# A change to a kernel

A Trainium2 kernel in Tile. Each change is traced through the code before it is run; then its result is given, and at the end why.

## The inputs

From the reference program:

~~~python
D_MODEL = 1024
BATCH = 1
SEQ = 512
DEPTH = 1
GM_W = 512
GM_GROUPS = 4
GM_CHUNK = 128
ML_H = 4
ML_DH = 128
ML_W = ML_H * ML_DH
ML_CHUNK = 64
CONV_K = 4
NSA_H = 8
NSA_G = 2
NSA_R = NSA_H // NSA_G
NSA_DH = 64
NSA_W = NSA_H * NSA_DH
NSA_KV = NSA_G * NSA_DH
NSA_NB = 3
CMP_BLOCK = 32
CMP_STRIDE = 16
SEL_BLOCK = 64
TOP_N = 8
WINDOW = 512
NSA_QC = 32
N_BRANCH = 3
D_FF = 4 * D_MODEL
EPS = 1e-6
NEG = -1e30
BIG = 1e4
F32 = jnp.float32
SPLIT_SIZES = (GM_W, GM_W, ML_W, ML_W, ML_W, ML_W, ML_H, ML_H, NSA_W, NSA_KV, NSA_KV, NSA_KV, NSA_KV, NSA_KV, NSA_KV, NSA_H * NSA_NB, D_MODEL, D_MODEL, D_MODEL)
P_TOTAL = sum(SPLIT_SIZES)
kernel_name = 'hybrid_gmlp_mlstm_nsa_block'
_first_inputs = setup_inputs
_narrow_inputs = setup_inputs
~~~

The reference program's inputs, by name, type and shape:

~~~text
x: float32 [1, 512, 1024]
c: float32 [1, 1024]
g_norm1: float32 [1, 1024]
g_norm2: float32 [1, 1024]
w_ada: float32 [1, 1024, 6144]
b_ada: float32 [1, 6144]
w_in: float32 [1, 1024, 7456]
gm_ln_g: float32 [1, 512]
gm_ln_b: float32 [1, 512]
gm_ws: float32 [1, 4, 128, 128]
gm_bs: float32 [1, 4, 128]
ml_conv_w: float32 [1, 4, 1024]
ml_conv_b: float32 [1, 1024]
ml_gate_b: float32 [1, 8]
ml_norm_g: float32 [1, 512]
nsa_pe_k: float32 [1, 32, 64]
nsa_pe_v: float32 [1, 32, 64]
nsa_phi_k1: float32 [1, 2048, 64]
nsa_phi_k2: float32 [1, 64, 64]
nsa_phi_v1: float32 [1, 2048, 64]
nsa_phi_v2: float32 [1, 64, 64]
w_up_a: float32 [1, 512, 1024]
w_up_b: float32 [1, 512, 1024]
w_up_c: float32 [1, 512, 1024]
w_out: float32 [1, 1024, 1024]
w_mlp1: float32 [1, 1024, 4096]
w_mlp2: float32 [1, 4096, 1024]
g_final: float32 [1024]
~~~

## The kernel

This version passes the check below. Parts that the changes do not touch are left out, as marked.

~~~python
from contextlib import ExitStack
import concourse.bass as bass
import concourse.tile as tile
from concourse import mybir
from concourse.masks import make_identity
from concourse._compat import with_exitstack
F32 = mybir.dt.float32
F32R = mybir.dt.float32r
AF = mybir.ActivationFunctionType
ALU = mybir.AluOpType
AX = mybir.AxisListType
P = 128
S = 512
D = 1024
KD = D // P
NT = S // P
FF = 4096
NF = FF // P
EPS = 1e-6
NEG = -1e33
GELU_C = 0.7978845608028654
GELU_A = 0.044715
ML_SCALE = 128.0 ** -0.5
SPLIT_SB = (0,1,2,3)
SLOPES = [2.0 ** (-(h + 1)) for h in range(8)]
V_C, V_G1, V_G2, V_SH1, V_SC1, V_SH2, V_SC2, V_CB, V_CW, V_PEK, V_PEV, V_LNG, V_LNB, V_NG, V_N = (
    0, 8, 16, 24, 32, 40, 48, 56, 64, 96, 128, 160, 164, 168, 172)
R_GB, R_BS = 0, 8
ZT_NKC, ZT_NVC, ZT_GU, ZT_MQK, ZT_SIG = 0, 1, 2, 6, 14
def boff(tb):
    return tb * (tb + 1) // 2 * P
def doff(sb):
    return [0, 512, 896, 1152][sb]
@with_exitstack
def trunk_kernel(ctx: ExitStack, tc: tile.TileContext, x, vecs, rows, late_rows, ada1, w_ada,
                 w_early, w_zt, w_tok, w_small, phi1, phi2, ws_t, w_up, w_out, w_m1, w_m2, out):
    nc = tc.nc
    V, A, G, T = nc.vector, nc.scalar, nc.gpsimd, nc.tensor
    const = ctx.enter_context(tc.tile_pool(name="const", bufs=1))
    stream = ctx.enter_context(tc.tile_pool(name="stream", bufs=2))
    small = ctx.enter_context(tc.tile_pool(name="small", bufs=2))
    psum = ctx.enter_context(tc.tile_pool(name="psum", bufs=2, space=bass.MemoryType.PSUM))
    work = ctx.enter_context(tc.tile_pool(name="work", bufs=1))
    nsa_scope, first_scope, win_scope, gm_scope, ml_scope = [ExitStack() for _ in range(5)]
    nsa = nsa_scope.enter_context(tc.tile_pool(name="nsa", bufs=1, reuse_waits="tile"))
    first = first_scope.enter_context(tc.tile_pool(name="first", bufs=1, reuse_waits="tile"))
    SLOTS = {"h": 16, "yc": 8, "kv": 20, "mr": 8}
    def page(tag, name, dt=F32, width=S):
        t = work.tile([P, 520 if tag == "kv" else S], dt, name=name, tag=tag, bufs=SLOTS[tag])
        return t[:, :width]
    def temp(pool, name, tag, bufs, dt=F32, width=S):
        return pool.tile([P, width], dt, name=name, tag=tag, bufs=bufs)
    def bank(tag, name):
        return psum.tile([P, 512], F32, name=name, tag=tag)
    def f(ap):
        return ap.bitcast(F32)
    def split(hi, lo, src, scale=None):
        if scale is None:
            A.copy(hi, src)
            V.tensor_tensor(lo, src, f(hi), op=ALU.subtract)
        else:
            A.activation(hi, src, AF.Copy, scale=scale)
            V.scalar_tensor_tensor(lo, src, scale, f(hi), op0=ALU.mult, op1=ALU.subtract)
    def load(src, cols):
        raw = stream.tile([P, D], F32, name="w_raw", tag="raw", bufs=3)
        nc.sync.dma_start(raw[:, :cols], src)
        return raw[:, :cols]
    def chunk(src, cols=D, pool_lo=False):
        raw = load(src, cols)
        hi = stream.tile([P, D], F32R, name="w_hi", tag="hi")[:, :cols]
        lo = stream.tile([P, D], F32R, name="w_lo", tag="lo")[:, :cols]
        A.copy(hi, raw)
        (G if pool_lo else V).tensor_tensor(lo, raw, f(hi), op=ALU.subtract)
        return hi, lo
    def mm3(ps, ah, al, bh, bl, first, last):
        T.matmul(ps, ah, bh, start=first, stop=False)
        T.matmul(ps, ah, bl, start=False, stop=False)
        T.matmul(ps, al, bh, start=False, stop=last)
    def rstd_of(ss, n, name, scale=1.0 / D):
        r = small.tile([P, n], F32, name=name)
        V.tensor_scalar(r, ss, scale, EPS, op0=ALU.mult, op1=ALU.add)
        G.tensor_tensor(r, r, mhalf[:, 0:r.shape[1]], op=ALU.pow)
        return r
    def tsl(tb):
        return slice(tb * P, (tb + 1) * P)
    vec = const.tile([P, V_N], F32, name="vec")
    nc.sync.dma_start(vec, vecs)
    xt = []
    for tb in range(NT):
        pr = []
        for hf in range(2):
# ... lines 92 to 95 left out
    ident = const.tile([P, P], F32, name="ident")
    make_identity(nc, ident)
    mhalf = const.tile([P, 16], F32, name="mhalf")
    G.memset(mhalf, -0.5)
    ones = const.tile([P, P], F32, name="ones")
    V.memset(ones, 1.0)
    cond = const.tile([P, KD], F32, name="cond")
    cth = small.tile([P, KD], F32, name="cth")
    A.activation(cth, vec[:, V_C:V_C + 8], AF.Tanh, scale=0.5)
    V.scalar_tensor_tensor(cth, cth, 1.0, vec[:, V_C:V_C + 8], op0=ALU.add, op1=ALU.mult)
    V.tensor_scalar(cond, cth, 0.5, None, op0=ALU.mult)
    bsc1 = nsa.tile([P, 8], F32, name="bsc1")
    V.tensor_scalar(bsc1, vec[:, V_SC1:V_SC1 + 8], 1.0, None, op0=ALU.add)
    ss1 = small.tile([P, NT, 2], F32, name="ss1")
    xT = [first.tile([P, 4, S], F32, name=f"xT{hf}") for hf in range(2)]
    for tb in range(NT):
        for hf in range(2):
# ... lines 113 to 125 left out
    ssum = small.tile([P, NT], F32, name="ssum")
    V.tensor_tensor(ssum, ss1[:, :, 0], ss1[:, :, 1], op=ALU.add)
    r1 = rstd_of(ssum, NT, "r1")
    rb = first.tile([P, S], F32, name="rb")
    dg = first.tile([P, S], F32, name="dg")
    for tb in range(NT):
        V.tensor_scalar(dg[:, tsl(tb)], ident, r1[:, tb:tb + 1], None, op0=ALU.mult)
    hh, hl = [], []
# ... lines 134 to 145 left out
        acc = temp(first, "ada_acc", "acc", 2, width=D)
        prod = [acc[:, i * 256:(i + 1) * 256] for i in (1, 2, 3)]
        acc = acc[:, 0:256]
# ... lines 149 to 155 left out
        G.tensor_tensor(prod[0], prod[0], prod[1], op=ALU.add)
        G.tensor_tensor(prod[0], prod[0], prod[2], op=ALU.add)
        V.tensor_tensor(acc, acc, prod[0], op=ALU.add)
        accs_[j] = [(acc, ones[:, 0:1])]
    def early_h(j):
        tp = bank("T", "ada_T")
# ... lines 162 to 170 left out
        ab = small.tile([P, 2], F32, name="ab")
# ... lines 172 to 176 left out
        A.activation(hi, h, AF.Identity, bias=ab[:, 1:2])
# ... lines 178 to 180 left out
    with tc.manual_schedule(engines={mybir.EngineType.PE}):
# ... lines 182 to 194 left out
    master = nsa.tile([P, 512], F32, name="master")
    G.iota(master, pattern=[[1, 512]], base=-384, channel_multiplier=-1, allow_small_or_imprecise_dtypes=True)
    G.affine_select(out=master, in_=master, pattern=[[-1, 512]], compare_op=ALU.is_ge, fill=NEG, base=384,
                    channel_multiplier=1)
    cmaster = nsa.tile([P, NT, 32], F32, name="cmaster")
    G.iota(cmaster, pattern=[[-128, NT], [16, 32]], base=0, channel_multiplier=-1,
           allow_small_or_imprecise_dtypes=True)
    G.tensor_scalar(cmaster, cmaster, 15.5, None, op0=ALU.add)
    G.affine_select(out=cmaster, in_=cmaster, pattern=[[128, NT], [-16, 32]], compare_op=ALU.is_ge, fill=NEG,
                    base=-31, channel_multiplier=1)
    flag = const.tile([P, 1], F32, name="flag")
    G.memset(flag, 1.0)
    G.affine_select(out=flag, in_=flag, pattern=[[0, 1]], compare_op=ALU.is_ge, fill=0.0, base=-31,
                    channel_multiplier=1)
    dmask = const.tile([P, P], F32, name="dmask")
    G.memset(dmask, 0.0)
    G.affine_select(out=dmask, in_=dmask, pattern=[[1, P]], compare_op=ALU.is_ge, fill=-NEG, base=0,
                    channel_multiplier=-1)
    p2 = nsa.tile([64, 192], F32, name="p2")
    nc.sync.dma_start(p2, phi2)
    gb = nsa.tile([P, 8], F32, name="gb")
    nc.sync.dma_start(gb, rows[R_GB:R_GB + 8].partition_broadcast(P))
    def zt(n, pool_lo=False):
        wh, wl = chunk(w_zt[n], D, pool_lo)
        ps = bank("mm", "zt")
        for k in range(KD):
            mm3(ps, wh[:, tsl(k)], wl[:, tsl(k)], hh[k], hl[k], k == 0, k == KD - 1)
        return ps
    def ztok(n, evac, pool_lo=True):
        ps = [bank("mm", "ztok") for _ in range(2)]
        for c in range(2):
            wh, wl = chunk(w_tok[n * 2 + c], D, pool_lo)
            for tb in range(NT):
                o = ps[tb // 2][:, (tb % 2) * 256:(tb % 2) * 256 + 256]
                for kk in range(4):
                    k = 4 * c + kk
                    ws_ = slice(kk * 256, (kk + 1) * 256)
                    T.matmul(o, hh[k][:, tsl(tb)], wh[:, ws_], start=k == 0 and tb % 2 == 0, stop=False)
                    T.matmul(o, hl[k][:, tsl(tb)], wh[:, ws_], start=False, stop=False)
                    T.matmul(o, hh[k][:, tsl(tb)], wl[:, ws_], start=False, stop=k == KD - 1 and tb % 2 == 1)
            if c == 0:
                yield 1
        for tb in range(NT):
            evac(tb, ps[tb // 2][:, (tb % 2) * 256:(tb % 2) * 256 + 256])
        yield 1
    Q2 = [page("kv", f"q2_{h}", F32R) for h in range(8)]
    Khh, Kll = {}, {}
    def evac_q(h):
        ps = early[h // 2]
        r = (h % 2) * 64
        o = 64 - r
        A.activation(Q2[h][r:r + 64, :], ps[r:r + 64, :], AF.Copy, scale=0.125)
        V.scalar_tensor_tensor(Q2[h][o:o + 64, :], ps[r:r + 64, :], 0.125, f(Q2[h][r:r + 64, :]), op0=ALU.mult,
                               op1=ALU.subtract)
    def evac_k(br, g):
        ps = early[4 + br]
        Khh[br, g] = page("kv", "khh", F32R)
        Kll[br, g] = page("kv", "kll", F32R)
        r = g * 64
        o = 64 - r
        A.copy(Khh[br, g][r:r + 64, :], ps[r:r + 64, :])
        A.copy(Khh[br, g][o:o + 64, :], ps[r:r + 64, :])
        V.tensor_tensor(Kll[br, g][r:r + 64, :], ps[r:r + 64, :], f(Khh[br, g][r:r + 64, :]), op=ALU.subtract)
        V.tensor_copy(Kll[br, g][o:o + 64, :], f(Kll[br, g][r:r + 64, :]))
    for h in range(8):
        evac_q(h)
    for br in range(2):
        for g in range(2):
            evac_k(br, g)
    vc = []
    kch = nsa.tile([P, 64], F32R, name="kch")
    kcl = nsa.tile([P, 64], F32R, name="kcl")
    wins = {}
    first_scope.close()
    cw = win_scope.enter_context(tc.tile_pool(name="cw", bufs=1, reuse_waits="tile"))
    def windows(n, ps, pe):
        w = temp(cw, "win", "win", 2, width=D).rearrange("p (m g c) -> p m g c", m=16, g=2)
        G.memset(w[:, :, :, 31:32], 0.0)
        for g in range(2):
# ... lines 274 to 282 left out
    def halves(name, src, eng):
        t = temp(cw, name, name, 2, F32R, width=2 * D).rearrange("p (m s c) -> p m s c", m=16, s=2)
        A.copy(t[:, :, 0, :], src)
        eng.tensor_tensor(t[:, :, 1, :], src, f(t[:, :, 0, :]), op=ALU.subtract)
        return t
# ... lines 288 to 290 left out
    def compress(n):
        hp = bank("S", "hid")
        for m in range(16):
            T.matmul(hp[:, :128], phis[n][:, m].rearrange("p s c -> p (s c)"),
                     wins[n][:, m].rearrange("p s c -> p (s c)"), start=m == 0, stop=m == 15)
        hs = small.tile([64, 64], F32, name="c_hid")
        t1 = small.tile([64, 64], F32, name="c_t1")
        A.copy(t1, hp[64:128, :64])
        V.tensor_tensor(t1, t1, hp[:64, 64:128], op=ALU.add)
        V.tensor_tensor(hs, t1, hp[:64, :64], op=ALU.add)
        V.tensor_tensor(t1, hs, hs, op=ALU.mult)
        V.tensor_scalar(t1, t1, GELU_A, 1.0, op0=ALU.mult, op1=ALU.add)
        V.tensor_tensor(t1, t1, hs, op=ALU.mult)
        A.activation(t1, t1, AF.Tanh, scale=GELU_C)
        V.scalar_tensor_tensor(t1, t1, 1.0, hs, op0=ALU.add, op1=ALU.mult)
        V.tensor_scalar(hs, t1, 0.5, None, op0=ALU.mult)
        if n == 0:
            kp = bank("S", "kcmp")
            T.matmul(kp[:, :64], p2[:, 0:128], hs, start=True, stop=True)
            split(kch, kcl, kp[:, :64])
            return
        for g in range(2):
            hr = small.tile([64, 4, 32], F32, name="c_rep")
            V.tensor_copy(hr, hs[:, g * 32:(g + 1) * 32].unsqueeze(1).to_broadcast([64, 4, 32]))
            vp = bank("S", "vcmp")
            T.matmul(vp[:, :64], hr.rearrange("e r c -> e (r c)"), p2[:, 128:192], start=True, stop=True)
            vv = nsa.tile([P, 128], F32R, name=f"vc{g}")
            split(vv[:, 0:64], vv[:, 64:128], vp[:, :64])
            vc.append(vv)
    windows(0, zt(ZT_NKC, pool_lo=True), V_PEK)
    windows(1, zt(ZT_NVC, pool_lo=True), V_PEV)
    V2 = [page("kv", f"v2_{tb}", F32R).rearrange("p (b g e) -> p b g e", b=2, g=2) for tb in range(NT)]
    V32 = [nsa.tile([P, 2, 2, 128], F32, name=f"v32_{tb}") for tb in range(NT)]
    mg = const.tile([P, NT, 8], F32, name="mg")
    gate = const.tile([P, NT, 24], F32, name="gate")
    gv3 = gate.rearrange("p t (h b) -> p t h b", b=3)
    sm = [bank(t, "sm") for t in ("mm", "mm", "acc", "acc")]
    for c, (k0, k1) in enumerate(((0, 3), (3, 6), (6, 8))):
        wh, wl = chunk(w_small[:, k0 * 288:k1 * 288], (k1 - k0) * 288, pool_lo=True)
        for tb in range(NT):
            for k in range(k0, k1):
                ws_ = slice((k - k0) * 288, (k - k0 + 1) * 288)
                T.matmul(sm[tb][:, :288], hh[k][:, tsl(tb)], wh[:, ws_], start=k == 0, stop=False)
                T.matmul(sm[tb][:, :288], hl[k][:, tsl(tb)], wh[:, ws_], start=False, stop=False)
                T.matmul(sm[tb][:, :288], hh[k][:, tsl(tb)], wl[:, ws_], start=False, stop=k == KD - 1)
    for tb in range(NT):
        src = sm[tb][:, 0:256].rearrange("p (b g e) -> p b g e", b=2, g=2)
        V.tensor_copy(V32[tb][:, :, :, 0:64], src)
        G.memset(V32[tb][:, :, :, 64:128], 0.0)
        split(V2[tb][:, :, :, 0:64], V2[tb][:, :, :, 64:128], V32[tb][:, :, :, 0:64])
        V.tensor_tensor(mg[:, tb, :], sm[tb][:, 256:264], gb, op=ALU.add)
        A.activation(gate[:, tb, :], sm[tb][:, 264:288], AF.Tanh, scale=0.5)
    V.tensor_scalar(gate, gate, 1.0, 0.5, op0=ALU.add, op1=ALU.mult)
    V.tensor_scalar(gv3[:, 0, :, 0], gv3[:, 0, :, 0], flag, None, op0=ALU.mult)
    compress(0)
    compress(1)
    win_scope.close()
    att = nsa_scope.enter_context(tc.tile_pool(name="att", bufs=1, reuse_waits="tile"))
    ych = [None] * 4
    ycl = [None] * 4
    pc = {}
    def cmp_scores(g):
        cb = temp(nsa, "cbias", "cb", 1)
        for r in range(4):
            V.tensor_scalar(cb.rearrange("p (t r c) -> p t r c", t=4, r=4)[:, :, r, :], cmaster,
                            SLOPES[g * 4 + r], None, op0=ALU.mult)
        sp = bank("S", "cS")
        for r in range(4):
            for tb in range(NT):
                o = (tb * 4 + r) * 32
                q = Q2[g * 4 + r][:, tsl(tb)]
                T.matmul(sp[:, o:o + 32], q, kch[:, g * 32:(g + 1) * 32], start=True, stop=False)
                T.matmul(sp[:, o:o + 32], q, kcl[:, g * 32:(g + 1) * 32], start=False, stop=True)
        cs = cb
        V.tensor_tensor(cs, sp, cb, op=ALU.add)
        c3 = cs.rearrange("p (n c) -> p n c", c=32)
        cm = small.tile([P, 16], F32, name="cmx")
        V.tensor_reduce(cm, c3, axis=AX.X, op=ALU.max)
        V.tensor_tensor(c3, c3, cm.unsqueeze(2).to_broadcast([P, 16, 32]), op=ALU.subtract)
        A.activation(cs, cs, AF.Exp)
        V.tensor_reduce(cm, c3, axis=AX.X, op=ALU.add)
        V.reciprocal(cm, cm)
        cg = small.tile([P, 16], F32, name="cgate")
        V.tensor_tensor(cg.rearrange("p (t r) -> p t r", t=4), cm.rearrange("p (t r) -> p t r", t=4),
                        gv3[:, :, g * 4:(g + 1) * 4, 0], op=ALU.mult)
        V.tensor_tensor(c3, c3, cg.unsqueeze(2).to_broadcast([P, 16, 32]), op=ALU.mult)
        tp = bank("T", "cT")
        for tb in range(NT):
            T.transpose(tp[:, tsl(tb)], cs[:, tsl(tb)], ident)
        pch, pcl = temp(att, "pch", "pc", 2, F32R), temp(att, "pcl", "pc", 2, F32R)
        split(pch, pcl, tp)
        pc[g] = (pch, pcl)
    bias_of = {}
    accs = {}
    yraw = {}
    def weights(h, br):
        g = h // 4
        if br == 0:
            bias_of[h] = temp(att, "bias", "bias", 2)
            G.tensor_scalar(bias_of[h], master, SLOPES[h], None, op0=ALU.mult)
        bias = bias_of[h]
        sb_ = temp(att, "scores", "sb", 3, width=1280)
        mx = small.tile([P, NT], F32, name="mx", bufs=3)
        sums = small.tile([P, NT], F32, name="sums", bufs=3)
        for tb in range(NT):
            n = (tb + 1) * P
            sp = bank("S", "S")
            q = Q2[h][:, tsl(tb)]
            T.matmul(sp[:, :n], q, Khh[br, g][:, :n], start=True, stop=False)
            T.matmul(sp[:, :n], q, Kll[br, g][:, :n], start=False, stop=True)
            V.tensor_tensor_reduce(out=sb_[:, boff(tb):boff(tb) + n], in0=sp[:, :n], in1=bias[:, 512 - n:],
                                   scale=1.0, scalar=-3e38, op0=ALU.add, op1=ALU.max, accum_out=mx[:, tb:tb + 1])
        V.tensor_scalar(mx, mx, -1.0, None, op0=ALU.mult)
        for tb in range(NT):
            b = sb_[:, boff(tb):boff(tb) + (tb + 1) * P]
            A.activation(b, b, AF.Exp, bias=mx[:, tb:tb + 1], accum_out=sums[:, tb:tb + 1])
        V.reciprocal(sums, sums)
        V.tensor_tensor(sums, sums, gv3[:, :, h, br + 1], op=ALU.mult)
        for tb in range(NT):
            n = (tb + 1) * P
            b = sb_[:, boff(tb):boff(tb) + n]
            if tb % 2 == 0:
                G.tensor_tensor(b, b, sums[:, tb:tb + 1].to_broadcast([P, n]), op=ALU.mult)
            else:
                V.tensor_scalar(b, b, sums[:, tb:tb + 1], None, op0=ALU.mult)
        return sb_
    def values(h, br, sb_):
        g, r = divmod(h, 4)
        pr = slice(r * 32, r * 32 + 32)
        if br == 0:
            accs[h] = bank("acc", "pv")
            T.matmul(accs[h], vc[g][pr, :], pc[g][0][pr, :], start=True, stop=False)
            T.matmul(accs[h], vc[g][pr, :], pc[g][1][pr, :], start=False, stop=False)
        acc = accs[h]
        for sb in range(NT):
            c0 = sb * P
            tp = bank("T", "pT")
            for tb in range(sb, NT):
                T.transpose(tp[:, tsl(tb)], sb_[:, boff(tb) + c0:boff(tb) + c0 + P], ident)
            last = br == 1 and sb == NT - 1
            if sb in SPLIT_SB:
                ph, pl = temp(att, "pt_hi", "pt", 8, F32R), temp(att, "pt_lo", "pt", 8, F32R)
                split(ph[:, c0:], pl[:, c0:], tp[:, c0:])
                vv = V2[sb][:, br, g, :]
                T.matmul(acc[:, c0:], vv, ph[:, c0:], start=False, stop=False)
                T.matmul(acc[:, c0:], vv, pl[:, c0:], start=False, stop=last)
            else:
                pt = temp(att, "pt", "pt", 8)
                A.copy(pt[:, c0:], tp[:, c0:])
                T.matmul(acc[:, c0:], V32[sb][:, br, g, :], pt[:, c0:], start=False, stop=last)
        if br == 0:
            return
        i = h // 2
        if h % 2 == 0:
            yraw[i] = [temp(att, "y_c", "y_c", 2) for _ in range(2)]
        for part, y in enumerate(yraw[i]):
            A.copy(y[(h % 2) * 64:(h % 2) * 64 + 64, :], acc[part * 64:part * 64 + 64, :])
        if h % 2 == 1:
            y, y2 = yraw[i]
            G.tensor_tensor(y, y, y2, op=ALU.add)
            ych[i], ycl[i] = page("yc", "yc_hi", F32R), page("yc", "yc_lo", F32R)
            A.copy(ych[i], y)
            G.tensor_tensor(ycl[i], y, f(ych[i]), op=ALU.subtract)
    gvr = [None] * 4
    gur = [None] * 4
    yah = [None] * 4
    yal = [None] * 4
    def evac_gv(half):
        def ev(tb, ps):
            if half == 0:
                gvr[tb] = page("mr", "gv")
            A.copy(gvr[tb][:, half * 256:half * 256 + 256], ps)
        return ev
    def gelu2(ts):
        tmp = [temp(gm, "g_tmp", "tmp", 6) for _ in ts]
        for t, u in zip(ts, tmp):
            A.activation(u, t, AF.Square)
        for t, u in zip(ts, tmp):
            V.tensor_scalar(u, u, GELU_A, 1.0, op0=ALU.mult, op1=ALU.add)
        for t, u in zip(ts, tmp):
            V.tensor_tensor(u, u, t, op=ALU.mult)
            A.activation(u, u, AF.Tanh, scale=GELU_C)
        for t, u in zip(ts, tmp):
            V.scalar_tensor_tensor(t, u, 1.0, t, op0=ALU.add, op1=ALU.mult)
    def gmlp():
        gelu2(gvr)
        yield
        gelu2(gur)
        yield
        st = small.tile([P, NT, 2], F32, name="gst")
        for tb in range(NT):
            s6 = small.tile([P, 6], F32, name="g_s6", bufs=4)
            V.bn_stats(s6, gvr[tb])
            V.bn_aggr(st[:, tb, :], s6)
        rs = rstd_of(st[:, :, 1], NT, "g_rs", scale=0.25)
        V.tensor_scalar(rs, rs, 0.5, None, op0=ALU.mult)
        yield
        vh, vl = [], []
        for tb in range(NT):
            V.tensor_scalar(gvr[tb], gvr[tb], st[:, tb, 0:1], rs[:, tb:tb + 1], op0=ALU.subtract, op1=ALU.mult)
            vh.append(page("kv", "gv_hi", F32R))
            vl.append(page("kv", "gv_lo", F32R))
            split(vh[tb], vl[tb], gvr[tb])
        yield
        for g in range(4):
            gs = tsl(g)
            ps = bank("S", "mix")
            for c in range(NT):
                mm3(ps[:, tsl(c)], vh[c][:, gs], vl[c][:, gs], wsh[:, gs], wsl[:, gs], True, True)
            y = temp(gm, "y_a", "tmp", 6)
            V.scalar_tensor_tensor(y.rearrange("p (c t) -> p c t", c=4), ps.rearrange("p (c t) -> p c t", c=4),
                                   vec[:, V_LNG + g:V_LNG + g + 1],
                                   bsr[:, gs].unsqueeze(1).to_broadcast([P, 4, P]), op0=ALU.mult, op1=ALU.add)
            V.tensor_tensor(y, y, gur[g], op=ALU.mult)
            yah[g], yal[g] = page("mr", "ya_hi", F32R), page("mr", "ya_lo", F32R)
            split(yah[g], yal[g], y, scale=0.5)
            yield
    bias_t = const.tile([P, 10, 4], F32, name="d_bias")
    em = const.tile([P, NT, 4], F32, name="em")
    mprow = const.tile([4, S], F32, name="mprow")
    def mlstm_gates():
        lf, e, u, w = [small.tile([P, NT, 4], F32, name=f"lf{i}", bufs=1) for i in range(4)]
        fg = mg[:, :, 4:8]
        V.tensor_scalar(e, fg, -1.0, None, op0=ALU.mult)
        V.tensor_tensor(e, e, fg, op=ALU.min)
        A.activation(e, e, AF.Exp)
        V.tensor_scalar(u, e, 1.0, None, op0=ALU.add)
        V.tensor_scalar(w, u, -1.0, None, op0=ALU.add)
        V.tensor_tensor(w, e, w, op=ALU.subtract)
        V.reciprocal(lf, u)
        V.tensor_tensor(w, w, lf, op=ALU.mult)
        A.activation(u, u, AF.Ln)
        V.tensor_tensor(u, u, w, op=ALU.add)
        V.scalar_tensor_tensor(lf, fg, 0.0, u, op0=ALU.min, op1=ALU.subtract)
        def row(name):
            return temp(gm, name, "row", 4)[:4, :]
        lfr, ir, br = row("lfr"), row("ir"), row("br")
        for dst, src in ((lfr, lf), (ir, mg)):
            tp = bank("T", "gT")
            for tb in range(NT):
                T.transpose(tp[:4, tsl(tb)], src[:, tb, 0:4], ident)
            V.tensor_copy(dst, tp[:4, :])
        for tb in range(NT):
            V.tensor_tensor_scan(br[:, tsl(tb)], ones[:4, :], lfr[:, tsl(tb)], 0.0, ALU.mult, ALU.add)
        mr = row("mr")
        V.tensor_tensor_scan(mr, lfr, ir, 0.0, ALU.add, ALU.max)
        V.tensor_tensor(mprow, mr, br, op=ALU.subtract)
        yield
        tq = bank("T", "gT2")
        for tb in range(NT):
            T.transpose(tq[:, 40 + tb * 4:44 + tb * 4], mr[:, tsl(tb)], ident[:4, :4])
        cur = ir
        n = 0
        V.tensor_tensor(cur, ir, br, op=ALU.subtract)
        for dl in range(NT):
            if dl:
                w4 = (NT - dl) * P
                V.tensor_tensor(cur[:, :w4].rearrange("h (b t) -> h b t", t=P),
                                cur[:, :w4].rearrange("h (b t) -> h b t", t=P),
                                br.rearrange("h (b t) -> h b t", t=P)[:, dl - 1:NT - 1, P - 1:P].to_broadcast(
                                    [4, NT - dl, P]), op=ALU.add)
            for sb in range(NT - dl):
                T.transpose(tq[:, n * 4:n * 4 + 4], cur[:, tsl(sb)], ident[:4, :4])
                n += 1
        V.tensor_copy(bias_t.rearrange("p n h -> p (n h)"), tq[:, :40])
        A.activation(em.rearrange("p t h -> p (t h)"), tq[:, 40:56], AF.Exp, scale=-1.0)
        yield
# ... lines 558 to 561 left out
    den = const.tile([P, NT, 4], F32, name="den")
    qk = {}
    ready = set()
    def evac_mv(half):
        def ev(tb, ps):
            if half == 0:
                mvh[tb] = page("kv", "mv_hi", F32R, 520).rearrange("p (h e) -> p h e", h=4)
                mvl[tb] = page("kv", "mv_lo", F32R)
            hs = slice(2 * half, 2 * half + 2)
            split(mvh[tb][:, hs, 0:128], mvl[tb][:, half * 256:half * 256 + 256].rearrange("p (h e) -> p h e", h=2),
                  ps.rearrange("p (h e) -> p h e", h=2))
            A.copy(mvh[tb][:, hs, 128:130], onez[:, 0:2].unsqueeze(1).to_broadcast([P, 2, 2]))
        return ev
    def evac_og(half):
        def ev(tb, ps):
            if half == 0:
                og[tb] = temp(post, "og", "og", 4)
            o = og[tb][:, half * 256:half * 256 + 256]
            A.activation(o, ps, AF.Tanh, scale=0.5)
        return ev
# ... lines 582 to 584 left out
        A.activation(y, ps, AF.Identity, scale=cw(3), bias=vec[:, V_CB + i:V_CB + i + 1])
# ... lines 586 to 588 left out
        A.activation(th, y, AF.Tanh, scale=0.5)
        V.scalar_tensor_tensor(y, th, 1.0, y, op0=ALU.add, op1=ALU.mult)
# ... lines 591 to 603 left out
        for sb in range(NT):
# ... lines 605 to 609 left out
        ph, pl = temp(ml_, "p_hi", "p_hi", 2, F32R, width=1280), temp(ml_, "p_lo", "p_lo", 2, F32R, width=1280)
        (qh, ql), (kh, kl) = qk[h], qk[4 + h]
        for sb in range(NT):
# ... lines 613 to 640 left out
    mst = const.tile([P, NT, 4, 2], F32, name="m_st")
    def head_stats(h):
        for tb in range(NT):
            s6 = small.tile([P, 6], F32, name="m_s6", bufs=4)
            V.bn_stats(s6, nums[tb][:, tsl(h)])
            V.bn_aggr(mst[:, tb, h, :], s6)
    def chain(*gens):
        for g_ in gens:
            yield from g_
    def mlstm_out():
        r = small.tile([P, NT, 4], F32, name="m_r", bufs=1)
        v = small.tile([P, NT, 4], F32, name="m_v", bufs=1)
        V.tensor_scalar(r, den, -1.0, None, op0=ALU.mult)
        V.tensor_tensor(r, r, den, op=ALU.max)
        V.tensor_tensor(r, r, em, op=ALU.max)
        V.reciprocal(r, r)
        V.tensor_tensor(v, mst[:, :, :, 1], r, op=ALU.mult)
        V.tensor_tensor(v, v, r, op=ALU.mult)
        V.tensor_scalar(v, v, EPS, None, op0=ALU.add)
        G.tensor_tensor(v.rearrange("p t h -> p (t h)"), v.rearrange("p t h -> p (t h)"), mhalf, op=ALU.pow)
        V.tensor_tensor(r, r, v, op=ALU.mult)
        yield
        for tb in range(NT):
# ... lines 664 to 678 left out
    mh, ml = [None] * 8, [None] * 8
    def merge(b, yh, yl, pool_lo=True):
        for jp in range(4):
            sig = []
            for u in range(2):
                ps = zt(ZT_SIG + b * 8 + 2 * jp + u, pool_lo)
                s_ = temp(post, "sig", "sig", 2)
                A.activation(s_, ps, AF.Tanh, scale=0.5)
                sig.append(s_)
                yield 1
            wh, wl = chunk(w_up[b][jp], D, pool_lo)
            for u in range(2):
                j = 2 * jp + u
                ps = bank("mm", "up")
                for k in range(4):
                    mm3(ps, wh[:, tsl(u * 4 + k)], wl[:, tsl(u * 4 + k)], yh[k], yl[k], k == 0, k == 3)
                if macc[j] is None:
                    macc[j] = temp(post, "merged", "m", 8)
                    V.scalar_tensor_tensor(macc[j], sig[u], 1.0, ps, op0=ALU.add, op1=ALU.mult)
                else:
                    V.scalar_tensor_tensor(sig[u], sig[u], 1.0, ps, op0=ALU.add, op1=ALU.mult)
                    V.tensor_tensor(macc[j], macc[j], sig[u], op=ALU.add)
                if b == 1:
                    t_ = "yc" if j < 4 else "mr"
                    mh[j], ml[j] = page(t_, "merged_hi", F32R), page(t_, "merged_lo", F32R)
                    split(mh[j], ml[j], macc[j], scale=0.5)
            yield 1
    def fill_gmlp():
        for hf in range(2):
            yield from ztok(hf, evac_gv(hf))
        for g in range(4):
            ps = zt(ZT_GU + g, True)
            gur[g] = page("mr", "gu")
            A.copy(gur[g], ps)
            yield 1
    def fill_mv():
        for half in range(2):
            yield from ztok(2 + half, evac_mv(half))
    def fill_og():
        for half in range(2):
            yield from ztok(4 + half, evac_og(half))
    def run(gen, n=1):
        for _ in range(n):
            next(gen, None)
    fill = fill_gmlp()
    steps = [(h, br) for h in range(8) for br in range(2)]
    pend = None
    for n, (h, br) in enumerate(steps):
        if n % 8 == 0:
            cmp_scores(h // 4)
        sb_ = weights(h, br)
        if n % 2 == 0:
            run(fill)
        if pend is not None:
            values(*pend)
        pend = (h, br, sb_)
    values(*pend)
    nsa_scope.close()
    post = ctx.enter_context(tc.tile_pool(name="post", bufs=1, reuse_waits="tile"))
    gm = gm_scope.enter_context(tc.tile_pool(name="gm", bufs=1, reuse_waits="tile"))
    onez = const.tile([P, 2], F32, name="onez")
    G.memset(onez[:, 0:1], 1.0)
    G.memset(onez[:, 1:2], 0.0)
    ngh = const.tile([P, 4], F32, name="ngh")
    V.tensor_scalar(ngh, vec[:, V_NG:V_NG + 4], 0.5, None, op0=ALU.mult)
    bsr = gm.tile([P, 512], F32, name="bsr")
# ... lines 745 to 747 left out
    G.affine_select(out=wst.rearrange("p (g t) -> p g t", g=4), in_=wst.rearrange("p (g t) -> p g t", g=4),
                    pattern=[[0, 4], [1, P]], compare_op=ALU.is_ge, fill=0.0, base=0, channel_multiplier=-1)
    wsh = gm.tile([P, 512], F32R, name="wsh")
    wsl = gm.tile([P, 512], F32R, name="wsl")
    wp = bank("T", "ws_sum")
    T.matmul(wp, ones, wst, start=True, stop=True)
    for g in range(4):
        V.scalar_tensor_tensor(bsr[:, tsl(g)], wp[:, tsl(g)], vec[:, V_LNB + g:V_LNB + g + 1], bsr[:, tsl(g)],
                               op0=ALU.mult, op1=ALU.add)
    split(wsh, wsl, wst)
    side = chain(mlstm_gates(), gmlp())
    mv = fill_mv()
    mc = merge(2, ych, ycl)
    for n in range(4):
        run(mv)
        run(side)
    for _ in side:
        run(mc)
    gm_scope.close()
    ml_ = ml_scope.enter_context(tc.tile_pool(name="ml", bufs=1, reuse_waits="tile"))
    ma = merge(0, yah, yal)
    both = chain(mc, ma)
    for h in range(4):
        for i in (h, 4 + h):
            ps = zt(ZT_MQK + i, True)
            run(both)
            conv(i, ps)
        head_weights(h)
        run(both)
        if h:
            head_values(h - 1)
            head_stats(h - 1)
        run(both)
    og_ = fill_og()
    run(og_, 2)
    head_values(3)
    head_stats(3)
    run(og_, 2)
    for _ in mlstm_out():
        run(both)
    for _ in both:
        pass
    ml_scope.close()
    late = ctx.enter_context(tc.tile_pool(name="late", bufs=1, reuse_waits="tile"))
    def ada_acc(piece):
        acc = [late.tile([P, S], F32, name="ada2", tag="ada2", bufs=2) for _ in range(2)]
        for k in range(KD):
            raw = late.tile([P, D], F32, name="ada_raw", tag="araw", bufs=2)
# ... lines 796 to 805 left out
    def ada_cols(piece, dst, add):
        for acc in ada_acc(piece):
            if acc is None:
                yield
        tp = bank("T", "ada_c")
        for j in range(8):
            T.matmul(tp[:, 2 * j:2 * j + 2], acc[j // 4][:, tsl(j % 4)], ones[:, 0:2], start=True, stop=True)
        V.tensor_tensor(dst, tp[:, 0:16:2], add, op=ALU.add)
        yield
    gts_ = {}
    def ada_bcast(piece, row):
        for acc in ada_acc(piece):
# ... lines 818 to 820 left out
        for hf in range(2):
            r = late.tile([P, S], F32, name="gt", tag="gt", bufs=2)
# ... lines 823 to 829 left out
    ab2 = const.tile([P, 2, 8], F32, name="ab2")
    def modulation():
        yield from ada_bcast(2, 0)
        yield from ada_cols(3, ab2[:, 1, :], vec[:, V_SH2:V_SH2 + 8])
        yield from ada_cols(4, ab2[:, 0, :], vec[:, V_SC2:V_SC2 + 8])
        V.scalar_tensor_tensor(ab2[:, 0, :], ab2[:, 0, :], 1.0, vec[:, V_G2:V_G2 + 8], op0=ALU.add, op1=ALU.mult)
    mod = modulation()
    for _ in merge(1, ybh, ybl):
        run(mod, 2)
    for _ in mod:
        pass
    x1 = [[page("h", "x1") for _ in range(2)] for _ in range(NT)]
    for tb in range(NT):
        for hf in range(2):
            nc.sync.dma_start(x1[tb][hf], x[tsl(tb), hf * 512:(hf + 1) * 512])
    def lm(name, dt):
        return temp(post, name, "m", 8, dt)
    def lw(name, dt):
        return temp(late, name, "w", 8, dt)
    def lkv(name, dt):
        return page("kv", name, dt)
    def tok_gemm(chunks, ah, al, finish, tags, held=None):
        ps = [bank(t, "tok") for t in tags]
        n = len(chunks)
        nh = len(held) // 4 if held else 0
        def step(tb, k, wh, wl):
            T.matmul(ps[tb], ah[k][:, tsl(tb)], wh, start=k == 0, stop=False)
            T.matmul(ps[tb], al[k][:, tsl(tb)], wh, start=False, stop=False)
            T.matmul(ps[tb], ah[k][:, tsl(tb)], wl, start=False, stop=k == 2 * n - 1)
# ... lines 859 to 871 left out
        for tb in range(NT):
# ... lines 873 to 875 left out
    def add_out(hf, gt, ss=None, then=None):
        def fin(tb, ps):
            t = temp(post, "o_tmp", "sig", 2)
            V.tensor_tensor(t, ps, gt[hf], op=ALU.mult)
            V.tensor_tensor(x1[tb][hf], x1[tb][hf], t, op=ALU.add)
            if ss is not None:
                A.activation(t, x1[tb][hf], AF.Square, accum_out=ss[:, tb, hf:hf + 1])
            if then is not None:
                then(tb)
        return fin
    ss2 = small.tile([P, NT, 2], F32, name="ss2")
    hh2 = [page("kv", "h2_hi", F32R) for _ in range(KD)]
    hl2 = [page("kv", "h2_lo", F32R) for _ in range(KD)]
    def rstd_block(ss, tb, name):
        s_ = small.tile([P, 1], F32, name=name + "s", bufs=4)
        V.tensor_tensor(s_, ss[:, tb, 0:1], ss[:, tb, 1:2], op=ALU.add)
        r = small.tile([P, 1], F32, name=name, bufs=4)
        V.tensor_scalar(r, s_, 1.0 / D, EPS, op0=ALU.mult, op1=ALU.add)
        G.tensor_tensor(r, r, mhalf[:, 0:r.shape[1]], op=ALU.pow)
        return r
    def norm2(tb):
        r = rstd_block(ss2, tb, "r2")
        for hf in range(2):
# ... lines 899 to 912 left out
    ss3 = small.tile([P, NT, 2], F32, name="ss3")
    gfin = [page("h", "gfin") for _ in range(2)]
    for hf in range(2):
        nc.sync.dma_start(gfin[hf], late_rows[2 * D + hf * 512:2 * D + (hf + 1) * 512].partition_broadcast(P))
    mod = ada_bcast(5, 1)
    def final(tb):
        r = rstd_block(ss3, tb, "r3")
        for hf in range(2):
            V.scalar_tensor_tensor(x1[tb][hf], x1[tb][hf], r, gfin[hf], op0=ALU.mult, op1=ALU.mult)
            nc.sync.dma_start(out[tsl(tb), hf * 512:(hf + 1) * 512], x1[tb][hf])
# ... lines 923 to 939 left out
        for hf in range(2):
# ... lines 941 to 949 left out
    def cols(v):
        return v.reshape(-1, P).T
    def tiles_t(w):
        k, n = w.shape
        return w.reshape(k // P, P, n // P, P).transpose(2, 1, 0, 3).reshape(n // P, P, k)
    def tiles_k(w):
        k, n = w.shape
        return w.reshape(k // 256, 2, P, n // 512, 512).transpose(3, 0, 2, 1, 4).reshape(-1, P, 1024)
# ... lines 958 to 969 left out
    at = 0
# ... lines 971 to 976 left out
    w_zt = tiles_t(np.concatenate([o["nkc"], o["nvc"], o["gu"], o["mq"], o["mk"], o["ga"], o["gb"], o["gc"]], axis=1))
    w_tok = np.concatenate([o["gv"], o["mv"], o["mo"]], axis=1)
    w_tok = w_tok.reshape(2, 4, P, 6, 256).transpose(3, 0, 2, 1, 4).reshape(12, P, D)
# ... lines 980 to 994 left out
def kernel(**inputs):
# ... lines 996 to 1001 left out
    for name, a in packed.items():
        a = np.ascontiguousarray(a)
        arrays[f"in_{name}"] = a
        args.append(nc.dram_tensor(f"in_{name}", a.shape, mybir.dt.from_np(a.dtype), kind="ExternalInput").ap())
    args.append(nc.dram_tensor("out_0", (S, D), F32, kind="ExternalOutput").ap())
# ... lines 1007 to 1011 left out
~~~

## The check

Each version is built for the chip and then run in the instruction-level simulator with its race detector on. The run must end, and the outputs must be finite and agree with the reference within bounds. A version can fail by a data race, a semaphore race, a deadlock, NaN or inf, wrong values, a read of memory that it has not written, or a refusal by the build. The simulator fills memory that was never written with NaN and refuses most reads of bytes that still belong to an earlier tile. Tile gives a tile its slot at its first write; tiles of one tag take their slots in the order in which the code first writes them, while other ready work may be reordered; a deadlock over slots is found when the kernel is built. The race detector takes semaphore waits and drains, with what follows from them, as order. Queue order serves between TensorE's matmuls and transposes, except in the row-tile case below; on another engine it does not order a compute instruction's write after an earlier compute instruction's read, whatever the distance. It also counts as data races, when nothing orders them, two engines on one PSUM bank and 32-partition quadrant, reads included; two matmuls from different row tiles of one tiling mode into one bank and quadrant; and two Pool instructions in which different Q7 cores both read or both write the same 16 partitions, the cores being counted from each operand's start partition. A wait on an engine's compute instruction covers its earlier compute instructions. Most reads of SBUF or PSUM bytes last written under another tensor's name are refused, padding included.

## Change 1, to the kernel above

~~~diff
--- before.py
+++ after.py
@@ -21,6 +21,8 @@
 GELU_C = 0.7978845608028654
 GELU_A = 0.044715
 ML_SCALE = 128.0 ** -0.5
+SB_BUFS = 3
+PRE_FILL = 16
 SPLIT_SB = (0,1,2,3)
 SLOPES = [2.0 ** (-(h + 1)) for h in range(8)]
 V_C, V_G1, V_G2, V_SH1, V_SC1, V_SH2, V_SC2, V_CB, V_CW, V_PEK, V_PEV, V_LNG, V_LNB, V_NG, V_N = (
@@ -237,8 +239,14 @@
         for tb in range(NT):
             evac(tb, ps[tb // 2][:, (tb % 2) * 256:(tb % 2) * 256 + 256])
         yield 1
-    Q2 = [page("kv", f"q2_{h}", F32R) for h in range(8)]
+    Q2 = {}
     Khh, Kll = {}, {}
+    for g in range(2):
+        for h in range(4 * g, 4 * g + 4):
+            Q2[h] = page("kv", f"q2_{h}", F32R)
+        for br in range(2):
+            Khh[br, g] = page("kv", "khh", F32R)
+            Kll[br, g] = page("kv", "kll", F32R)
     def evac_q(h):
         ps = early[h // 2]
         r = (h % 2) * 64
@@ -248,8 +256,6 @@
                                op1=ALU.subtract)
     def evac_k(br, g):
         ps = early[4 + br]
-        Khh[br, g] = page("kv", "khh", F32R)
-        Kll[br, g] = page("kv", "kll", F32R)
         r = g * 64
         o = 64 - r
         A.copy(Khh[br, g][r:r + 64, :], ps[r:r + 64, :])
@@ -342,17 +348,13 @@
         A.activation(gate[:, tb, :], sm[tb][:, 264:288], AF.Tanh, scale=0.5)
     V.tensor_scalar(gate, gate, 1.0, 0.5, op0=ALU.add, op1=ALU.mult)
     V.tensor_scalar(gv3[:, 0, :, 0], gv3[:, 0, :, 0], flag, None, op0=ALU.mult)
-    compress(0)
-    compress(1)
-    win_scope.close()
-    att = nsa_scope.enter_context(tc.tile_pool(name="att", bufs=1, reuse_waits="tile"))
     ych = [None] * 4
     ycl = [None] * 4
     pc = {}
     def cmp_scores(g):
         cb = temp(nsa, "cbias", "cb", 1)
         for r in range(4):
-            V.tensor_scalar(cb.rearrange("p (t r c) -> p t r c", t=4, r=4)[:, :, r, :], cmaster,
+            G.tensor_scalar(cb.rearrange("p (t r c) -> p t r c", t=4, r=4)[:, :, r, :], cmaster,
                             SLOPES[g * 4 + r], None, op0=ALU.mult)
         sp = bank("S", "cS")
         for r in range(4):
@@ -363,82 +365,91 @@
                 T.matmul(sp[:, o:o + 32], q, kcl[:, g * 32:(g + 1) * 32], start=False, stop=True)
         cs = cb
         V.tensor_tensor(cs, sp, cb, op=ALU.add)
+        yield
         c3 = cs.rearrange("p (n c) -> p n c", c=32)
         cm = small.tile([P, 16], F32, name="cmx")
         V.tensor_reduce(cm, c3, axis=AX.X, op=ALU.max)
         V.tensor_tensor(c3, c3, cm.unsqueeze(2).to_broadcast([P, 16, 32]), op=ALU.subtract)
+        yield
         A.activation(cs, cs, AF.Exp)
+        yield
         V.tensor_reduce(cm, c3, axis=AX.X, op=ALU.add)
         V.reciprocal(cm, cm)
         cg = small.tile([P, 16], F32, name="cgate")
         V.tensor_tensor(cg.rearrange("p (t r) -> p t r", t=4), cm.rearrange("p (t r) -> p t r", t=4),
                         gv3[:, :, g * 4:(g + 1) * 4, 0], op=ALU.mult)
         V.tensor_tensor(c3, c3, cg.unsqueeze(2).to_broadcast([P, 16, 32]), op=ALU.mult)
+        yield
         tp = bank("T", "cT")
         for tb in range(NT):
             T.transpose(tp[:, tsl(tb)], cs[:, tsl(tb)], ident)
-        pch, pcl = temp(att, "pch", "pc", 2, F32R), temp(att, "pcl", "pc", 2, F32R)
+        pch, pcl = temp(att, "pch", "pc", 4, F32R), temp(att, "pcl", "pc", 4, F32R)
         split(pch, pcl, tp)
         pc[g] = (pch, pcl)
-    bias_of = {}
-    accs = {}
-    yraw = {}
-    def weights(h, br):
-        g = h // 4
-        if br == 0:
-            bias_of[h] = temp(att, "bias", "bias", 2)
-            G.tensor_scalar(bias_of[h], master, SLOPES[h], None, op0=ALU.mult)
-        bias = bias_of[h]
-        sb_ = temp(att, "scores", "sb", 3, width=1280)
-        mx = small.tile([P, NT], F32, name="mx", bufs=3)
-        sums = small.tile([P, NT], F32, name="sums", bufs=3)
-        for tb in range(NT):
-            n = (tb + 1) * P
-            sp = bank("S", "S")
-            q = Q2[h][:, tsl(tb)]
-            T.matmul(sp[:, :n], q, Khh[br, g][:, :n], start=True, stop=False)
-            T.matmul(sp[:, :n], q, Kll[br, g][:, :n], start=False, stop=True)
-            V.tensor_tensor_reduce(out=sb_[:, boff(tb):boff(tb) + n], in0=sp[:, :n], in1=bias[:, 512 - n:],
-                                   scale=1.0, scalar=-3e38, op0=ALU.add, op1=ALU.max, accum_out=mx[:, tb:tb + 1])
-        V.tensor_scalar(mx, mx, -1.0, None, op0=ALU.mult)
-        for tb in range(NT):
+        yield
+    bias_of, accs, yraw, step_ = {}, {}, {}, {}
+    def scores(n, tb):
+        h, br = divmod(n, 2)
+        if tb == 0:
+            if br == 0:
+                bias_of[h] = temp(att, "bias", "bias", 2)
+                G.tensor_scalar(bias_of[h], master, SLOPES[h], None, op0=ALU.mult)
+            mx = small.tile([P, NT], F32, name="mx", bufs=3)
+            sums = small.tile([P, NT], F32, name="sums", bufs=3)
+            step_[n] = (temp(att, "scores", "sb", SB_BUFS, width=1280), mx, sums)
+        sb_, mx, _ = step_[n]
+        n_ = (tb + 1) * P
+        sp = bank("S", "S")
+        q = Q2[h][:, tsl(tb)]
+        T.matmul(sp[:, :n_], q, Khh[br, h // 4][:, :n_], start=True, stop=False)
+        T.matmul(sp[:, :n_], q, Kll[br, h // 4][:, :n_], start=False, stop=True)
+        V.tensor_tensor_reduce(out=sb_[:, boff(tb):boff(tb) + n_], in0=sp[:, :n_], in1=bias_of[h][:, 512 - n_:],
+                               scale=1.0, scalar=-3e38, op0=ALU.add, op1=ALU.max, accum_out=mx[:, tb:tb + 1])
+        if tb == NT - 1:
+            V.tensor_scalar(mx, mx, -1.0, None, op0=ALU.mult)
+    def exps(n, tb):
+        sb_, mx, sums = step_[n]
+        b = sb_[:, boff(tb):boff(tb) + (tb + 1) * P]
+        A.activation(b, b, AF.Exp, bias=mx[:, tb:tb + 1], accum_out=sums[:, tb:tb + 1])
+    def scale(n, t0, t1):
+        h, br = divmod(n, 2)
+        sb_, _, sums = step_[n]
+        V.reciprocal(sums[:, t0:t1], sums[:, t0:t1])
+        V.tensor_tensor(sums[:, t0:t1], sums[:, t0:t1], gv3[:, t0:t1, h, br + 1], op=ALU.mult)
+        for tb in range(t0, t1):
             b = sb_[:, boff(tb):boff(tb) + (tb + 1) * P]
-            A.activation(b, b, AF.Exp, bias=mx[:, tb:tb + 1], accum_out=sums[:, tb:tb + 1])
-        V.reciprocal(sums, sums)
-        V.tensor_tensor(sums, sums, gv3[:, :, h, br + 1], op=ALU.mult)
-        for tb in range(NT):
-            n = (tb + 1) * P
-            b = sb_[:, boff(tb):boff(tb) + n]
-            if tb % 2 == 0:
-                G.tensor_tensor(b, b, sums[:, tb:tb + 1].to_broadcast([P, n]), op=ALU.mult)
-            else:
-                V.tensor_scalar(b, b, sums[:, tb:tb + 1], None, op0=ALU.mult)
-        return sb_
-    def values(h, br, sb_):
+            V.tensor_scalar(b, b, sums[:, tb:tb + 1], None, op0=ALU.mult)
+    pts_ = {}
+    def turn(n, sb):
+        sb_ = step_[n][0]
+        c0 = sb * P
+        tp = bank("T", "pT")
+        for tb in range(sb, NT):
+            T.transpose(tp[:, tsl(tb)], sb_[:, boff(tb) + c0:boff(tb) + c0 + P], ident)
+        if sb in SPLIT_SB:
+            ph, pl = temp(att, "pt_hi", "pt", 8, F32R), temp(att, "pt_lo", "pt", 8, F32R)
+            split(ph[:, c0:], pl[:, c0:], tp[:, c0:])
+            pts_[n, sb] = (ph, pl)
+        else:
+            pt = temp(att, "pt", "pt", 8)
+            A.copy(pt[:, c0:], tp[:, c0:])
+            pts_[n, sb] = (pt,)
+    def apply(n, sb):
+        h, br = divmod(n, 2)
         g, r = divmod(h, 4)
-        pr = slice(r * 32, r * 32 + 32)
-        if br == 0:
+        if br == 0 and sb == 0:
+            pr = slice(r * 32, r * 32 + 32)
             accs[h] = bank("acc", "pv")
             T.matmul(accs[h], vc[g][pr, :], pc[g][0][pr, :], start=True, stop=False)
             T.matmul(accs[h], vc[g][pr, :], pc[g][1][pr, :], start=False, stop=False)
         acc = accs[h]
-        for sb in range(NT):
-            c0 = sb * P
-            tp = bank("T", "pT")
-            for tb in range(sb, NT):
-                T.transpose(tp[:, tsl(tb)], sb_[:, boff(tb) + c0:boff(tb) + c0 + P], ident)
-            last = br == 1 and sb == NT - 1
-            if sb in SPLIT_SB:
-                ph, pl = temp(att, "pt_hi", "pt", 8, F32R), temp(att, "pt_lo", "pt", 8, F32R)
-                split(ph[:, c0:], pl[:, c0:], tp[:, c0:])
-                vv = V2[sb][:, br, g, :]
-                T.matmul(acc[:, c0:], vv, ph[:, c0:], start=False, stop=False)
-                T.matmul(acc[:, c0:], vv, pl[:, c0:], start=False, stop=last)
-            else:
-                pt = temp(att, "pt", "pt", 8)
-                A.copy(pt[:, c0:], tp[:, c0:])
-                T.matmul(acc[:, c0:], V32[sb][:, br, g, :], pt[:, c0:], start=False, stop=last)
-        if br == 0:
+        c0 = sb * P
+        last = br == 1 and sb == NT - 1
+        t = pts_.pop((n, sb))
+        vv = (V2 if len(t) == 2 else V32)[sb][:, br, g, :]
+        for p_ in t:
+            T.matmul(acc[:, c0:], vv, p_[:, c0:], start=False, stop=last and p_ is t[-1])
+        if not last:
             return
         i = h // 2
         if h % 2 == 0:
@@ -449,7 +460,7 @@
             y, y2 = yraw[i]
             G.tensor_tensor(y, y, y2, op=ALU.add)
             ych[i], ycl[i] = page("yc", "yc_hi", F32R), page("yc", "yc_lo", F32R)
-            A.copy(ych[i], y)
+            G.tensor_copy(ych[i], y)
             G.tensor_tensor(ycl[i], y, f(ych[i]), op=ALU.subtract)
     gvr = [None] * 4
     gur = [None] * 4
@@ -703,42 +714,97 @@
                     mh[j], ml[j] = page(t_, "merged_hi", F32R), page(t_, "merged_lo", F32R)
                     split(mh[j], ml[j], macc[j], scale=0.5)
             yield 1
-    def fill_gmlp():
-        for hf in range(2):
-            yield from ztok(hf, evac_gv(hf))
-        for g in range(4):
-            ps = zt(ZT_GU + g, True)
-            gur[g] = page("mr", "gu")
-            A.copy(gur[g], ps)
-            yield 1
-    def fill_mv():
-        for half in range(2):
-            yield from ztok(2 + half, evac_mv(half))
+    def early_fill():
+        units = [("t", 0), ("t", 1), ("t", 2), ("t", 3)] + [("z", g) for g in range(4)] + [
+            ("t", 4), ("t", 5), ("t", 6), ("t", 7)]
+        def prep(u):
+            return chunk(w_tok[u[1]] if u[0] == "t" else w_zt[ZT_GU + u[1]], D, True)
+        nxt = prep(units[0])
+        for m, (kind, i) in enumerate(units):
+            wh, wl = nxt
+            if m + 1 < len(units):
+                nxt = prep(units[m + 1])
+            if kind == "z":
+                ps = bank("mm", "zt")
+                for k in range(KD):
+                    mm3(ps, wh[:, tsl(k)], wl[:, tsl(k)], hh[k], hl[k], k == 0, k == KD - 1)
+                    if k < KD - 1:
+                        yield
+                gur[i] = page("mr", "gu")
+                A.copy(gur[i], ps)
+                yield
+                continue
+            n, c = divmod(i, 2)
+            if c == 0:
+                ps = [bank("mm", "ztok") for _ in range(2)]
+            for tb in range(NT):
+                o = ps[tb // 2][:, (tb % 2) * 256:(tb % 2) * 256 + 256]
+                for kk in range(4):
+                    k = 4 * c + kk
+                    ws_ = slice(kk * 256, (kk + 1) * 256)
+                    T.matmul(o, hh[k][:, tsl(tb)], wh[:, ws_], start=k == 0 and tb % 2 == 0, stop=False)
+                    T.matmul(o, hl[k][:, tsl(tb)], wh[:, ws_], start=False, stop=False)
+                    T.matmul(o, hh[k][:, tsl(tb)], wl[:, ws_], start=False, stop=k == KD - 1 and tb % 2 == 1)
+                    if kk == 1 or (kk == 3 and (c == 0 or tb % 2 == 0)):
+                        yield
+                if c == 1 and tb % 2 == 1:
+                    ev = (evac_gv(0), evac_gv(1), evac_mv(0), evac_mv(1))[n]
+                    for t_ in (tb - 1, tb):
+                        ev(t_, ps[t_ // 2][:, (t_ % 2) * 256:(t_ % 2) * 256 + 256])
+                    yield
     def fill_og():
         for half in range(2):
             yield from ztok(4 + half, evac_og(half))
     def run(gen, n=1):
         for _ in range(n):
             next(gen, None)
-    fill = fill_gmlp()
-    steps = [(h, br) for h in range(8) for br in range(2)]
-    pend = None
-    for n, (h, br) in enumerate(steps):
-        if n % 8 == 0:
-            cmp_scores(h // 4)
-        sb_ = weights(h, br)
-        if n % 2 == 0:
-            run(fill)
-        if pend is not None:
-            values(*pend)
-        pend = (h, br, sb_)
-    values(*pend)
+    onez = const.tile([P, 2], F32, name="onez")
+    G.memset(onez[:, 0:1], 1.0)
+    G.memset(onez[:, 1:2], 0.0)
+    fill = early_fill()
+    compress(0)
+    run(fill, PRE_FILL // 2)
+    compress(1)
+    run(fill, PRE_FILL - PRE_FILL // 2)
+    win_scope.close()
+    att = nsa_scope.enter_context(tc.tile_pool(name="att", bufs=1, reuse_waits="tile"))
+    for _ in cmp_scores(0):
+        pass
+    NS = 16
+    cmp1 = cmp_scores(1)
+    left = 96 - PRE_FILL
+    E_ = mybir.EngineType
+    with tc.manual_schedule(engines={E_.PE, E_.Activation, E_.DVE}):
+        done = 0
+        for n in range(NS + 2):
+            for i in range(4):
+                if n < NS:
+                    scores(n, i)
+                if 1 <= n <= NS:
+                    if i < 3:
+                        for tb in ((0, 1), (2,), (3,))[i]:
+                            exps(n - 1, tb)
+                k = (n * 4 + i + 1) * left // (4 * (NS + 2))
+                if n >= 2 and i > 0:
+                    turn(n - 2, i)
+                run(fill, k - done)
+                done = k
+                if n >= 2 and i == 0:
+                    turn(n - 2, i)
+                if n >= 3 and i == 0:
+                    apply(n - 3, 3)
+                if n >= 2 and i > 0:
+                    apply(n - 2, i - 1)
+                if 1 <= n <= NS and i >= 2:
+                    scale(n - 1, 2 * i - 4, 2 * i - 2)
+                if n in (6, 7):
+                    run(cmp1)
+        apply(NS - 1, 3)
+        for _ in fill:
+            pass
     nsa_scope.close()
     post = ctx.enter_context(tc.tile_pool(name="post", bufs=1, reuse_waits="tile"))
     gm = gm_scope.enter_context(tc.tile_pool(name="gm", bufs=1, reuse_waits="tile"))
-    onez = const.tile([P, 2], F32, name="onez")
-    G.memset(onez[:, 0:1], 1.0)
-    G.memset(onez[:, 1:2], 0.0)
     ngh = const.tile([P, 4], F32, name="ngh")
     V.tensor_scalar(ngh, vec[:, V_NG:V_NG + 4], 0.5, None, op0=ALU.mult)
     bsr = gm.tile([P, 512], F32, name="bsr")
@@ -756,11 +822,7 @@
                                op0=ALU.mult, op1=ALU.add)
     split(wsh, wsl, wst)
     side = chain(mlstm_gates(), gmlp())
-    mv = fill_mv()
     mc = merge(2, ych, ycl)
-    for n in range(4):
-        run(mv)
-        run(side)
     for _ in side:
         run(mc)
     gm_scope.close()
~~~

### Trace

1. Hunks, in order.
 - New constants `SB_BUFS = 3`, `PRE_FILL = 16`.
 - `page("kv", ...)` calls for Q2, Khh, Kll are regrouped per g; the evac order is not altered.
 - `compress`, `win_scope.close()` and the `att` opening move down.
 - `cmp_scores` becomes a generator; the cb fill moves to Pool; tag `pc` goes from 2 to 4.
 - `weights`/`values` are cut into `scores`, `exps`, `scale`, `turn`, `apply` (tags sb, mx, sums, bias, pt, y_c; PSUM S, T, acc).
 - `A.copy(ych[i], y)` becomes `G.tensor_copy`.
 - `fill_gmlp` and `fill_mv` become `early_fill` (PSUM mm; tags hi, lo, raw, mr, kv).
 - `onez` moves up; a 16-step pipeline runs under `manual_schedule` for PE, Activation, DVE.
 - The later loop that interleaved `mv` and `side` is removed.

2. kv slots. There are 20: 8 Q2 + 8 K + 4 V2 = 20, all live in attention. `for h in range(8): evac_q(h)` and then `evac_k` still write in the old order, and slots come at first write, so the regrouped calls alone move no data. The first write of each K tile is still `A.copy(Khh...)` or the Kll subtract, under the same name.

3. Does `early_fill` yield what the driver counts? A "t" unit with c=0 yields at kk==1 and kk==3: 2 x 4 = 8. With c=1: tb 0 gives 2, tb 1 gives 1 plus 1 after the evacuation, and again for tb 2, 3: 8. A "z" unit gives 7 + 1 = 8. In total 12 x 8 = 96, which is `left = 96 - PRE_FILL` plus 16. The 16 before the pipeline are units t0 and t1, so the gv half 0 evacuation is complete there.

4. Can mv get kv slots inside attention? mv needs 8 tiles. The first is made by `evac_mv(0)` in unit t5, whose yields start at 72; its first evacuation lies in the run after yield 75, the 76th, so `k` must reach 60. `(s+1)*80//72 >= 60` gives s = 53, that is n=13, i=1. The second pair comes at the 80th, k = 64, s = 57, n=14, i=1. By then Q2[0..3] and K(., 0) have had their last reads in `scores(7, 3)` and `cmp_scores(0)`, all earlier in PE order: 8 released slots for 8 tiles. Q2[4], Q2[5] are past `scores(11, 3)` too. With slots taken from whatever is released, this closes. If slots were taken strictly in rotation by first write, the eighth mv tile would meet Q2[7], which is read until `scores(15, 3)`, after this point of the DVE order; that would be a cycle. Allocation is from a free pool, so rotation is not the rule, though this is the least certain spot.

5. Is each probability block ready when transposed? n=2: `turn(0, 0)` reads all four blocks of step 0. These were scaled at n=1: `scale(0, 0, 2)` at i=2 and `scale(0, 2, 4)` at i=3. The exponentials ran at n=1: tb 0, 1 at i=0, tb 2 at i=1, tb 3 at i=2. Each scale follows its exps, and `V.tensor_scalar(mx, mx, -1.0...)` was emitted at `scores(0, 3)`. Middle, n=9: turn(7), exps(8), scores(9). Last, n=17: turn(15, 0..3), apply(14, 3), apply(15, 0..2), then `apply(NS - 1, 3)` after the loop. Every pair (n, sb) is applied once.

6. sb slots. `scores(3, 0)` wants the slot of step 0. Its last reader, `turn(0, 3)`, is emitted at n=2, i=3, earlier in PE order. Steps n-2, n-1 and n use exactly 3. sums(n) is first written at n+1, after scale(n-3) at n-2. For bias, h-2 is last read in scores(2h-3). In pt, turn(n-2, i) is ahead of apply(n-2, i-1), so about 4 of 8 tiles are live. No slot cycle here.

7. PSUM in program order. S: one bank per `scores`, read at once by DVE; cmp1 adds one at n=6, read by the next `V.tensor_tensor`. T: each turn is split directly. acc: `apply(2h, 0)` opens, `apply(2h+1, 3)` closes and ACT evacuates, with two banks. mm: a ztok pair is evacuated at tb 1 and tb 3 before the next unit writes. Could start flags harm a half bank? tb 0 clears the bank with `start=k == 0 and tb % 2 == 0`; tb 1 then finds clear bits and overwrites, and the c=1 chunk adds. The PSUM page of the Trainium skill states these bits per quadrant and column, and no second start occurs within the open group. Interleaved scores or pv matmuls go to other banks.

8. Row tiles: `vc[g][pr, :]` uses 32 rows at r*32 into acc, the rest of that bank's matmuls use 128 rows. A second 32-row tile with another r enters the bank only after ACT's copies out. Closed by `A.copy(y[...], acc[...])`.

9. cmp1. It is run at n=6 and n=7, eight times, and yields five, so it ends. pc[1] is made by the fifth run (n=7, i=0). `apply(8, 0)` comes at n=10. cb has one slot: cmp_scores(0) finished its transposes first. pc needs four because pc[0] is read until apply(6, 0) at n=8, while pc[1] is made at n=7; `"pc", 4` covers that.

10. New Pool operands. `G.tensor_scalar` writes cb from cmaster, both SBUF; `G.tensor_copy(ych[i], y)` is SBUF to SBUF into F32R, and Pool already writes F32R in `lo`. The residual is taken against `f(ych[i])`, whatever was stored. No PSUM operand reaches Pool. All start at partition 0, so each core keeps its own partitions. cb then has a Pool write and a DVE read, a dependency Tile tracks.

11. Stream. `prep(units[m + 1])` at the start of unit m writes the hi/lo slots of unit m-1, whose matmuls are earlier in PE order. Pool computes lo from raw and hi; none of it waits on later PE work.

12. onez is written by two memsets before the fill starts, same tile name, so `A.copy(mvh..., onez...)` reads written bytes. mvh and mvl are set up in lines left out, before the call.

13. Space. att: pc 8192 + bias 4096 + sb 15360 + pt 16384 + y_c 4096 = 48128 B. work: 32768 + 16384 + 41600 + 16384 = 107136. stream: 12288 + 16384 = 28672. nsa: about 15168. const: about 5400. small: about 4200. Sum about 208700 B against about 208 KiB. It fits by about 4 KiB on the printed lines; left-out tiles could only use a little of it.

14. The removed loop. Side now runs ten times with mc: 10 of mc's 12 yields. `both` has 14 left against 16 runs over the heads; `next(gen, None)` absorbs the rest. In kv, mv 8 + gv 8 = 16 of 20 once attention is done. mr: gv 4 + gu 4 = 8, and ya reuses released ones. macc order stays branch 2, then 0, then 1. conv and head_weights are left out; the kv and mr live sets entering them are as before.

15. Weighing. No certain fault was met. The riskiest access is mv_hi/mv_lo taking kv slots under fixed engine order (step 4), closed by the eight group-0 tiles being released after `scores(7, 3)`. Next are the tight space in step 13 and slot waits across the fixed orders. The forecast is a pass, with deadlock as the main alternative.

Verdict before the run: it passes the check (chance of passing: 69 in 100).

### Result

The version passed the check.

## Why change 1 passed

A near version deadlocked:

~~~text
DeadlockException: Deadlock detected!
Tile x1_5687 (needed by I-5695, InstDMACopy from kernel.py::906) is waiting for a slot of tag 'h' of pool 'work' (bufs=16); all of that tag's slots are held by h_hi_234, h_hi_278, h_hi_334, h_hi_390, h_hi_446, h_hi_502, h_hi_558, h_hi_614, h_lo_235, h_lo_279, h_lo_335, h_lo_391, h_lo_447, h_lo_503, h_lo_559, h_lo_615.
Tile w_raw_2479 (needed by I-2480, InstDMACopy from kernel.py::68) is waiting for a slot of tag 'raw' of pool 'stream' (bufs=3); all of that tag's slots are held by w_raw_1946, w_raw_2104, w_raw_2289.
[cut]
~~~

From that version to this one:

~~~diff
--- before.py
+++ after.py
@@ -384,5 +384,5 @@
         for tb in range(NT):
             T.transpose(tp[:, tsl(tb)], cs[:, tsl(tb)], ident)
-        pch, pcl = temp(att, "pch", "pc", 2, F32R), temp(att, "pcl", "pc", 2, F32R)
+        pch, pcl = temp(att, "pch", "pc", 4, F32R), temp(att, "pcl", "pc", 4, F32R)
         split(pch, pcl, tp)
         pc[g] = (pch, pcl)
~~~

The deciding place is `temp(att, "pch", "pc", 4, F32R)`. The fifth `run(cmp1)`, at n=7, i=0, transposes the group 1 probabilities and runs `split(pch, pcl, tp)`, which writes two new `pc` tiles. Group 0's pair is still needed: `apply(6, 0)` reads `pc[0]`, and it is emitted by `apply(n - 2, i - 1)` at n=8, i=1. Four buffers hold both pairs, so nothing waits.

With two buffers, `A.copy(hi, src)` for `pch` needs a slot that only `apply(6, 0)` frees. PE, Activation and DVE are in `manual_schedule`, so their written order is kept. The two matmuls of `apply(6, 0)` that read `pc[0]` do not themselves need a turned tile, but on PE they stand behind `apply(5, 1)` (n=7, i=2). That needs the tiles of `turn(5, 1)` (n=7, i=1), whose Activation copy stands behind the blocked one. That closes a cycle.

The rule comes from the task's statement (slot at first write, slot deadlock found at build) and the code's fixed orders. The printed message names only `x1_5687` on `h` and `w_raw_2479` on `raw`; its rest is cut. Both are likely downstream: `w_raw` tiles are freed after `A.copy(hi, raw)` and the `lo` subtraction, which stall with Activation, and the `h_hi`/`h_lo` tiles have later matmul readers. The one-line difference makes `pc` the cause.

On a chip. No chip run of this version is shown, and a pass in the simulator leaves that open.

The trace in hindsight. The forecast was right. Step 9 decided it: it dated the write of `pc[1]` to n=7, the last read of `pc[0]` to n=8, and closed on `"pc", 4`. Recounted: 96 yields, mv evacuations at n=13 and n=14 (i=1 both), and 48128 B for att all hold. Step 15 ranked the `kv` slots as the riskiest place; the near run shows the `pc` count was at least as sharp. The pass settles step 4's doubt about rotation and step 13's doubt about space for this build. Step 13 rested partly on an estimate for small and on left-out tiles; steps 12 and 14 partly on left-out lines.

To carry over. When generator code is interleaved into fixed engine orders, find for each tag the emission point of the next tile's first write and of the old tile's last read. If the write comes first and the old tile's last read stands behind it through those orders and the waits between engines, the tag needs slots for both tiles.
